# A change to a kernel

A Trainium2 kernel in raw Bass. Each change is traced through the code before it is run; then its result is given, and at the end why.

## The inputs

From the reference program:

~~~python
D_MODEL = 1024
BATCH = 1
SEQ = 2048
DEPTH = 1
ATTN_HEADS = 8
ATTN_KV_HEADS = 2
ATTN_HEAD_DIM = 64
Q_PER_KV = ATTN_HEADS // ATTN_KV_HEADS
WINDOW = 128
ATTN_BLOCK = WINDOW
ATTN_WIDTH = ATTN_HEADS * ATTN_HEAD_DIM
KV_WIDTH = ATTN_KV_HEADS * ATTN_HEAD_DIM
HGRN_HEADS = 4
HGRN_KEY_DIM = 128
HGRN_VAL_DIM = 128
HGRN_WIDTH = HGRN_HEADS * HGRN_VAL_DIM
HGRN_KEY_WIDTH = HGRN_HEADS * HGRN_KEY_DIM
HGRN_CHUNK = 32
MIX_WIDTH = ATTN_WIDTH + HGRN_WIDTH
IN_SPLITS = [ATTN_WIDTH, KV_WIDTH, KV_WIDTH, HGRN_KEY_WIDTH, HGRN_KEY_WIDTH, HGRN_WIDTH, HGRN_WIDTH]
IN_WIDTH = sum(IN_SPLITS)
N_GROUPS = 4
EXPERTS_PER_GROUP = 8
N_EXPERTS = N_GROUPS * EXPERTS_PER_GROUP
TOP_K = 2
EXPERT_FF = D_MODEL // 4
NORM_EPS = 1e-6
NEG_INF = -1e30
CHUNK = 64
N_LEFT_CHUNKS = 8
BAND = (N_LEFT_CHUNKS + 1) * CHUNK
A_HEADS = 8
A_HEAD_DIM = 64
A_WIDTH = A_HEADS * A_HEAD_DIM
REL_CLIP = 256
B_HEADS = 8
B_HEAD_DIM = 64
B_WIDTH = B_HEADS * B_HEAD_DIM
IDX_HEADS = 8
IDX_DIM = 32
def setup_inputs(seed=0):
    out = dict(first_inputs(seed))
    for name, value in second_inputs(seed + 1).items():
        if name != "x":
            out[name + "_2"] = value
    return out
def setup_inputs(seed=0):
    import zlib
    import numpy as np
    out = dict(_drawn_inputs(seed))
    spreads = {}
    factors = {'ln1_pre': 4.233,
     'ln1_post': 4.482,
     'ln2_post': 8.0,
     'attn_sinks': 3.5,
     'attn_out_norm': 5.726,
     'hgrn_lb': 8.0,
     'hgrn_out_norm': 7.426,
     'b_router_group': 8.0,
     'b_router_expert': 5.827,
     'norm_gain_2': 5.774,
     'b_merge_2': 8.0,
     'rel_bias_2': 8.0}
    for name, (base, spread) in spreads.items():
        noise = np.random.default_rng([zlib.crc32(name.encode()), seed]).standard_normal(out[name].shape)
        drawn = base * np.exp(spread * noise) if base else spread * noise
        out[name] = __import__('jax').numpy.asarray(drawn.astype(out[name].dtype))
    for name, factor in factors.items():
        out[name] = (out[name] * factor).astype(out[name].dtype)
    return out
~~~

## The kernel

This version passes the check below. Parts that the changes do not touch are left out, as marked.

~~~python
import math
from contextlib import ExitStack, contextmanager
import numpy as np
import concourse.bass as bass
from concourse import mybir
F32 = mybir.dt.float32
F32R = mybir.dt.float32r
I32 = mybir.dt.int32
U32 = mybir.dt.uint32
ALU = mybir.AluOpType
ACT = mybir.ActivationFunctionType
AX = mybir.AxisListType
P = 128
T = 2048
D = 1024
KD = D // P
NB = T // P
EPS = 1e-6
NEG = -1e30
GONE = -3e38
AH, AKV, HD = 8, 2, 64
# ... lines 22 to 32 left out
BH = 8
IH, ID = 8, 32
TOPK = 256
ROPE = 24
W2 = dict(qa=0, ka=512, va=1024, ga=1536, qb=2048, kb=2560, vb=2624, gb=2688, iq=3200, ik=3456, iw=3488, za=3496, zb=4520)
IN2 = 5544
C_ID, C_TRI, C_AFTER, C_BEFORE, C_ONES, C_CHUNK = range(6)
# ... lines 40 to 59 left out
    rope = np.concatenate(angles(8) + angles(4), axis=1).astype(np.float32)
    j = np.arange(BAND)[None, :]
    lo = r[:, None] < CW
# ... lines 63 to 71 left out
    def sem(name):
        held.append(nc.alloc_semaphore(f"{stage}_{name}"))
        return held[-1]
# ... lines 75 to 77 left out
def pairs(eng, n, body):
    with eng.Fori(0, n // 2 - 1) as j:
        for u in range(2):
            body(2 * j + u, u, j + 1, False)
    body(n - 2, 0, n // 2, False)
    body(n - 1, 1, n // 2, True)
def settle(g, eng):
    eng.sem_inc(g.tick, 1)
# ... lines 86 to 102 left out
def overlapped(eng, n, step, ring=2):
    step((0, 0, 1), None)
    with eng.Fori(0, n // ring - 1) as j:
        for m in range(1, ring + 1):
            step((ring * j + m, m % ring, j + 1 + m // ring), (ring * j + m - 1, m - 1, j + 1))
    for i in range(n - ring + 1, n):
        step((i, i % ring, i // ring + 1), (i - 1, (i - 1) % ring, (i - 1) // ring + 1))
    step(None, (n - 1, (n - 1) % ring, n // ring))
def stage_front(nc, g):
# ... lines 112 to 116 left out
    STEPS = range(-1, NB + 1)
# ... lines 118 to 146 left out
    with ExitStack() as x:
        sb = lambda n, s, d=F32: x.enter_context(nc.sbuf_tensor(n, s, d))
        sem = x.enter_context(semaphores(nc, "front"))
# ... lines 150 to 158 left out
        xb = sb("f_x", [P, 4, D])
        junk = sb("f_junk", [P, D])
# ... lines 161 to 165 left out
        qT = sb("f_qT", [P, 2, PAIRS, P])
        kT = sb("f_kT", [P, 3, P])
# ... lines 168 to 177 left out
        at = mixin[:, 0:AW]
# ... lines 179 to 188 left out
        half = sb("f_half", [P, AH])
# ... lines 190 to 195 left out
        sm = sb("f_small", [P, 20, AH])
# ... lines 197 to 204 left out
        MX, NM, L, ES, RL, SSA, MSA, RSA, SSH, MSH, RSH, SSW, MSW, RSW, SSX, MSX, RSX, SS1, MS1, RS1 = range(20)
        done = {n: sem(f"{n}_done") for n in "xt cum mt w0 w1 g0 g1 g2 g3 g4 g5 td in kv oh ht rt qk tp pv md gr".split()}
# ... lines 207 to 215 left out
        x_loaded = [sem(f"x_loaded_{n}") for n in range(4)]
        win_loaded = [sem(f"win_loaded_{n}") for n in range(2)]
        wa_loaded = [sem(f"ada_loaded_{n}") for n in range(4)]
        wi = g.w_in[0].rearrange("(k p) n -> p k n", p=P)
# ... lines 220 to 229 left out
        with nc.Block() as block:
# ... lines 231 to 718 left out
            def _(v):
# ... lines 720 to 785 left out
                def residual(b):
                    v.wait_ge(rsw, b + 1)
                    v.wait_ge(done["mt"], b + 1)
                    for n in range(2):
                        c = slice(n * 512, (n + 1) * 512)
                        last = V.scalar_tensor_tensor(out=mixin[:, c], in0=ring(f"w{n}", b)[:, :], scalar=sm[:, RSW, 0:1], in1=g.gate[:, 0, c], op0=ALU.mult, op1=ALU.mult)
                    last.then_inc(read["w"], 1)
                    v.drain()
                    V.tensor_tensor(xb[:, b % 4, :], mixin[:], xb[:, b % 4, :], ALU.add).then_inc(x1_ready, 1)
# ... lines 795 to 809 left out
                def update(b):
                    v.wait_ge(done["kv"], b + 1)
                    for j in range(NCH):
                        nxt = state(b, j + 1) if j + 1 < NCH else state(b + 1, 0)
                        for h in range(HH):
                            c = slice(h * HK, (h + 1) * HK)
                            last = V.scalar_tensor_tensor(out=nxt[:, c], in0=state(b, j)[:, c], scalar=dec[:, NCH * h + j:NCH * h + j + 1],
# ... lines 817 to 842 left out
                def mixed(b):
# ... lines 844 to 846 left out
                    for h in range(HH):
                        c = slice(h * HK, (h + 1) * HK)
                        last = V.scalar_tensor_tensor(out=mixin[:, AW + h * HK:AW + (h + 1) * HK], in0=ring("oh", b)[:, c], scalar=sm[:, RSH, h:h + 1],
# ... lines 850 to 855 left out
                    V.tensor_tensor(g.logits[:, b, :], ring("rt", b)[:, 0:NG + NE], br[:], ALU.add).then_inc(read["rt"], 1)
# ... lines 857 to 1021 left out
def stage_experts(nc, g):
    LANES, PHASES = 2, 3
    STREAMS = LANES * PHASES
    TURNS = NS // STREAMS
    STEPS = NS // LANES
    RING = 3
    SKIP = 2 * NE * P
    PLACE, IN_ORDER, STREAM, TURN, LANE, ROW, STEP, OUT = range(8)
    with ExitStack() as x:
        sb = lambda n, s, d=F32: x.enter_context(nc.sbuf_tensor(n, s, d))
        sem = x.enter_context(semaphores(nc, "experts"))
# ... lines 1033 to 1035 left out
        xT = sb("e_rowsT", [P, KD, P])
# ... lines 1037 to 1039 left out
        ys = sb("e_out", [P, RING, D])
# ... lines 1041 to 1050 left out
        at = sb("e_at", [P, 8, 2 * NB])
# ... lines 1052 to 1058 left out
        px = x.enter_context(nc.psum_tensor("e_px", [P, 2, 512], F32))
        ph = x.enter_context(nc.psum_tensor("e_ph", [P, 2, 512], F32))
        pa = x.enter_context(nc.psum_tensor("e_pa", [P, 512], F32))
        py = x.enter_context(nc.psum_tensor("e_py", [P, 2, 512], F32))
# ... lines 1063 to 1066 left out
        xT_done, xT_read, up_done, sig_done, act_ready, aT_done, aT_read, down_done, y_read = map(
            sem, "rows_turned rows_read up_done sig_done act_ready act_turned act_read down_done out_read".split())
        gu_loaded, d_loaded = ([sem(f"{n}_{u}") for u in range(STREAMS)] for n in ("gateup_loaded", "down_loaded"))
        gathered, stored = ([sem(f"{n}_{u}") for u in range(RING)] for n in ("gathered", "stored"))
        stream = lambda t, lane: PHASES * lane + t % PHASES
        lane_cols = lambda lane: slice(lane * SLOT, (lane + 1) * SLOT)
        with nc.Block() as block:
            @block.sync
            def _(sp):
                for t in range(STEPS):
                    sp.wait_ge(y_read, 2 * t + 2)
                    sp.dma_start(g.ys[t * P:(t + 1) * P, :], ys[:, t % RING, :]).then_inc(stored[t % RING], 16)
                for u in range(RING):
                    sp.wait_ge(stored[u], 16 * (STEPS // RING))
            @block.gpsimd
            def _(pool):
                def load(w, into, t, lane, loaded):
                    slot = stream(t, lane) * TURNS + t // PHASES
                    pool.indirect_dma_start(out=into, out_offset=None, in_=w,
                                            in_offset=bass.IndirectOffsetOnAxis(ap=load_at[:, slot:slot + 1], axis=0),
                                            bounds_check=NE * P - 1, oob_is_err=False).then_inc(loaded[stream(t, lane)], 16)
# ... lines 1088 to 1100 left out
                def gather(t):
                    if t >= RING:
                        pool.wait_ge(xT_done, t - RING + 1)
                        settle(g, pool)
                    pool.indirect_dma_start(out=xg[:, t % RING, :], out_offset=None, in_=g.xn2[:, :],
                                            in_offset=bass.IndirectOffsetOnAxis(ap=ids[:, t:t + 1], axis=0)).then_inc(gathered[t % RING], 16)
# ... lines 1107 to 1124 left out
            def _(pe):
# ... lines 1126 to 1191 left out
            def _(act):
                act.wait_ge(group_arg, 1)
                nc.scalar.activation(gt[:], gt[:], ACT.Exp).then_inc(group_exp, 1)
                act.wait_ge(pair_arg, 1)
                nc.scalar.activation(gw[:, 1, :], gw[:, 1, :], ACT.Exp).then_inc(pair_exp, 1)
                for t in range(STEPS + 1):
                    if t < STEPS:
                        act.wait_ge(up_done, t + 1)
                        if t:
                            act.wait_ge(act_ready, t)
                        nc.scalar.activation(sg[:], ph[:, t % 2, 0:FF], ACT.Sigmoid).then_inc(sig_done, 1)
                    if t:
                        u = (t - 1) % RING
                        if t > RING:
                            act.wait_ge(stored[u], 16 * ((t - 1) // RING))
                        for n in range(2):
                            act.wait_ge(down_done, 2 * (t - 1) + n + 1)
                            nc.scalar.activation(ys[:, u, n * 512:(n + 1) * 512], py[:, n, :], ACT.Copy).then_inc(y_read, 1)
            @block.vector
            def _(v):
# ... lines 1212 to 1228 left out
                V.tensor_scalar(n_wide[:], g.square[0:NE, C_ONES, :], n_col[:, 0:1], None, ALU.mult).then_inc(slots_ready, 1)
# ... lines 1230 to 1272 left out
                for n in range(2):
                    c = slice(n * NB, (n + 1) * NB)
                    V.tensor_tensor(in_step[:, n, :, :], bc(at[:, STEP, c], STEPS), over_blocks(count_up[:, 0:STEPS], STEPS), ALU.is_equal)
                    V.tensor_tensor(in_row[n], bc(at[:, ROW, c], P), over_blocks(count_up, P), ALU.is_equal)
                    v.drain()
                    V.tensor_tensor(in_step[:, n, :, :], in_step[:, n, :, :], bc(token, STEPS), ALU.mult).then_inc(found, 1)
                V.scalar_tensor_tensor(out=at[:, OUT, :], in0=at[:, STEP, :], scalar=float(P), in1=at[:, ROW, :], op0=ALU.mult, op1=ALU.add)
                v.drain()
                for n in range(2):
                    V.tensor_copy(g.route[:, :, n], at[:, OUT, n * NB:(n + 1) * NB])
                v.wait_ge(ids_done, 1)
                V.tensor_copy(ids[:], px[:, 1, 0:STEPS])
# ... lines 1285 to 1287 left out
                V.tensor_tensor(gt[:], g.logits[:, :, 0:NG], bc(mg[:], NG), ALU.subtract).then_inc(group_arg, 1)
                V.tensor_tensor(gw[:, 1, :], g.top[:, 1, :], g.top[:, 0, :], ALU.subtract).then_inc(pair_arg, 1)
# ... lines 1290 to 1298 left out
                V.tensor_copy(g.route[:, :, 2].bitcast(F32), gw[:, 3, :])
                V.tensor_tensor(g.route[:, :, 3].bitcast(F32), gw[:, 3, :], gw[:, 1, :], ALU.mult)
                def evac_rows(t):
                    v.wait_ge(xT_done, t + 1)
                    for k in range(KD):
                        last = V.tensor_scalar(xT[:, k, :], px[:, k // 4, (k % 4) * P:(k % 4 + 1) * P], g.scale[:, 1, k:k + 1], g.shift[:, 1, k:k + 1], ALU.mult, ALU.add)
                    last.then_inc(xT_read, 1)
                evac_rows(0)
                for t in range(STEPS + 1):
                    if t:
                        v.wait_ge(aT_done, t)
                        if t >= 2:
                            v.wait_ge(down_done, 2 * (t - 1))
                        V.tensor_copy(aT[:], pa[:, 0:2 * P].rearrange("p (k t) -> p k t", k=2)).then_inc(aT_read, 1)
                    if t < STEPS:
                        v.wait_ge(sig_done, t + 1)
                        if t:
                            v.wait_ge(aT_done, t)
                        V.tensor_tensor(ac[:], ph[:, t % 2, 0:FF], sg[:], ALU.mult)
                        v.drain()
                        V.tensor_tensor(ac[:], ph[:, t % 2, FF:], ac[:], ALU.mult).then_inc(act_ready, 1)
                    if t + 1 < STEPS:
                        evac_rows(t + 1)
# ... lines 1322 to 1507 stand in the diff
    UNITS = [(t, c) for t in range(TG) for c in range(len(LATE))]
    BLOCKS = list(range(2, NB))
    WIDE = [P * (i + 1) for i in BLOCKS]
    AT = [sum(WIDE[:b]) for b in range(len(BLOCKS) + 1)]
    CHUNKS = [[512] * (n // 512) + [n % 512] * (n % 512 > 0) for n in WIDE]
    DOTS = [(b, h, c) for b in range(len(BLOCKS)) for h in range(IH) for c in range(len(CHUNKS[b]))]
    FIRST = [sum(IH * len(w) for w in CHUNKS[:b]) for b in range(len(BLOCKS) + 1)]
    DB, RB, WB, OB = 6, 6, 4, 4
    NBL = len(BLOCKS)
    def program():
        order, credit, dots = [], 0.0, 0
        for n, (t, c) in enumerate(UNITS):
            natural = LATE[c][0] == "va"
            for m in range(4 * KD if natural else KD):
                order.append(("product", n, m))
                if n >= 2:
                    credit += 0.375 if natural else 1.5
                while credit >= 1.0 and dots < len(DOTS):
                    order.append(("dot", dots, 0))
                    dots, credit = dots + 1, credit - 1.0
            order.append(("end", n, 0))
        return order
    ORDER = program()
    with ExitStack() as x:
        sb = lambda n, s, d=F32: x.enter_context(nc.sbuf_tensor(n, s, d))
        sem = x.enter_context(semaphores(nc, "late"))
        xT = sb("l_xT", [P, 2, KD, 512])
# ... lines 1535 to 1538 left out
        iq = sb("l_q", [P, 2, IH, P])
        qs = sb("l_q_parts", [P, 2, IH, P])
        iw = sb("l_iw", [P, NB, IH])
# ... lines 1542 to 1546 left out
        bit, least, trial, enough = (sb(f"l_{n}", [P, NBL], I32) for n in ("bit", "least", "trial", "enough"))
        count, floor = (sb(f"l_{n}", [P, NBL]) for n in ("count", "floor"))
        pd = [x.enter_context(nc.psum_tensor(f"l_dot{n}", [P, 512], F32)) for n in range(DB)]
        pu = [x.enter_context(nc.psum_tensor(f"l_unit{n}", [P, 512], F32)) for n in range(2)]
        (bm_loaded, iw_loaded, mask_loaded, k_loaded, k_head, k_ready, q_head, q_ready, dot, relu, acc, done, read, zeroed, zero_stored, pen_ready, pen_stored) = map(
            sem, ("bmerge_loaded iw_loaded mask_loaded ik_loaded k_head k_parts_ready q_head q_parts_ready dot_done relu_done accumulated "
                  "unit_done unit_read zeroed zero_stored penalty_ready penalty_stored").split())
        xT_loaded, q_loaded = ([sem(f"{n}_{u}") for u in range(2)] for n in ("xT_loaded", "iq_loaded"))
        w_loaded = [sem(f"w_loaded_{u}") for u in range(WB)]
        stored = [sem(f"stored_{u}") for u in range(OB)]
        wi = g.w_in_2[0].rearrange("(k p) n -> p k n", p=P)
        score = lambda b: sc[:, AT[b]:AT[b + 1]]
        with nc.Block() as block:
            @block.sync
            def _(sp):
                def load_w(n):
                    at = LATE[UNITS[n][1]][1]
                    sp.dma_start(w[:, n % WB, :, :], wi[:, :, at:at + P]).then_inc(w_loaded[n % WB], 16)
                def load_x(t):
                    sp.dma_start(xT[:, t % 2, :, :], g.xn3T.rearrange("(k p) t -> p k t", p=P)[:, :, t * 512:(t + 1) * 512]).then_inc(xT_loaded[t % 2], 16)
# ... lines 1567 to 1571 left out
                for n, (t, c) in enumerate(UNITS):
# ... lines 1573 to 1579 left out
                    cols = slice(t * 512, (t + 1) * 512)
# ... lines 1581 to 1586 left out
                    else:
                        dst = {"qa": g.qa2T, "ga": g.sgaT, "gb": g.sgbT, "za": g.gzT, "zb": g.gzT[D:2 * D, :]}[name]
                        sp.dma_start(dst[rows, cols], o).then_inc(stored[n % OB], 16)
# ... lines 1590 to 1592 left out
            def _(pool):
                for n in range(4):
                    pool.dma_start(ik[n * ID:(n + 1) * ID, :], g.ikT[:, :]).then_inc(k_loaded, 16)
                def load_q(b):
                    for n in range(4):
                        pool.dma_start(iq[n * ID:(n + 1) * ID, b % 2, :, :],
                                       g.iqT.rearrange("(h d) t -> d h t", d=ID)[:, :, BLOCKS[b] * P:(BLOCKS[b] + 1) * P]).then_inc(q_loaded[b % 2], 16)
# ... lines 1600 to 1611 left out
                for b in range(NBL):
                    pool.wait_ge(q_head, b + 1)
                    part = qs[64:P, b % 2, :, :]
                    nc.gpsimd.tensor_tensor(part.bitcast(F32R), iq[64:P, b % 2, :, :], part, ALU.subtract).then_inc(q_ready, 1)
# ... lines 1616 to 1624 left out
            def _(pe):
                def product(n, m):
                    t, c = UNITS[n]
                    if m == 0:
                        pe.wait_ge(w_loaded[n % WB], 16 * (n // WB + 1))
# ... lines 1630 to 1659 left out
            def _(act):
# ... lines 1661 to 1676 left out
                def evacuate(n):
                    name, _, cc = LATE[UNITS[n][1]]
# ... lines 1679 to 1701 left out
            def _(v):
# ... lines 1703 to 1710 left out
                for d, (b, h, c) in enumerate(DOTS):
                    n = CHUNKS[b][c]
                    cols = sc[:, AT[b] + c * 512:AT[b] + c * 512 + n]
                    gain = iw[:, BLOCKS[b], h:h + 1]
# ... lines 1715 to 1758 left out
def stage_attend(nc, g, banded):
    name = "banded" if banded else "sparse"
    NH = 8
    PAIRS = NH // 2
    KW = BAND if banded else T
    TILES = [min(BAND // P, i + 1) if banded else i + 1 for i in range(NB)]
# ... lines 1765 to 1768 left out
    STEPS = [(i, p) for i in range(NB) for p in range(PAIRS)]
# ... lines 1770 to 1788 left out
    with ExitStack() as x:
        sb = lambda n, s, d=F32: x.enter_context(nc.sbuf_tensor(f"{name}_{n}", s, d))
        sem = x.enter_context(semaphores(nc, name))
# ... lines 1792 to 1803 left out
        gate = sb("gate", [P, 2, 4, P])
# ... lines 1805 to 1808 left out
        L = sb("sums", [P, 2, NH])
# ... lines 1810 to 1815 left out
        const, qk, s_read, m_ready, p_ready, tp, pt_read, pv, inverse, rows_done, rows_read, y_ready, bias_ready, ext_stored, rows_stored = map(
# ... lines 1817 to 1825 left out
        with nc.Block() as block:
            @block.sync
            def _(sp):
                src = g.ka2T if banded else g.kbT
# ... lines 1830 to 1840 left out
                def load_q(i):
                    u, cols = i % 2, slice(i * P, (i + 1) * P)
# ... lines 1843 to 1870 left out
            def _(pool):
                for i in range(NB):
                    u = i % 2
                    pool.wait_ge(q_loaded[u], 32 * (i // 2 + 1))
                    if i >= 2:
                        pool.wait_ge(qk, first[i - 1])
                    settle(g, pool)
                    head(nc.gpsimd, q_parts[0][:, u, :, :], q[:, u, :, :])
                    pool.drain()
                    rest(nc.gpsimd, q_parts[1][:, u, :, :], q[:, u, :, :], q_parts[0][:, u, :, :]).then_inc(q_ready, 1)
            @block.tensor
            def _(pe):
                def scores(i, h, c):
# ... lines 1884 to 1891 left out
                    at = P * (i + 1 - TILES[i]) + 512 * c
# ... lines 1893 to 1908 left out
                def turn(i, p, c, m):
                    n, h = turned(i, p, c, m), 2 * p + m
                    if c == 0:
                        pe.wait_ge(p_ready, NH * i + h + 1)
                    free_bank(n + i)
                    for k in range(WIDTHS[i][c] // P):
                        mm = nc.tensor.transpose(bt[t_bank(n)][:, k * P:(k + 1) * P], Pb[:, h % PB, c * 512 + k * P:c * 512 + (k + 1) * P], g.square[:, C_ID, :])
                    mm.then_inc(tp, 1)
# ... lines 1917 to 1956 left out
            def _(act):
# ... lines 1958 to 1972 left out
                def probs(i, h):
# ... lines 1974 to 1979 left out
                    nc.scalar.activation(Pb[:, h % PB, 0:keys], S[:, h % 2, 0:keys], ACT.Exp, bias=mx[:, h % 2, 7:8],
                                         accum_out=L[:, i % 2, h:h + 1]).then_inc(p_ready, 1)
# ... lines 1982 to 2008 left out
            def _(v):
# ... lines 2010 to 2020 left out
                def rowmax(i, h):
# ... lines 2022 to 2025 left out
                    for c, w in enumerate(WIDTHS[i]):
# ... lines 2027 to 2029 left out
                        at = KW - P * TILES[i] + c * 512 if banded else c * 512
# ... lines 2031 to 2071 left out
        sb = lambda n, s, d=F32: x.enter_context(nc.sbuf_tensor(n, s, d))
        sem = x.enter_context(semaphores(nc, "output"))
# ... lines 2074 to 2077 left out
        xb = sb("o_x", [P, 2, D])
        mer = sb("o_merged", [P, 2, 2, KD, P])
        r = sb("o_res", [P, 2, D])
        junk = sb("o_junk", [P, D])
        sm = sb("o_small", [P, 4])
        half = sb("o_half", [P, 1])
        pb = [x.enter_context(nc.psum_tensor(f"o_branch{n}", [P, 512], F32)) for n in range(4)]
        po = [x.enter_context(nc.psum_tensor(f"o_out{n}", [P, 512], F32)) for n in range(2)]
        w_loaded, half_ready, br, br_read, merged, out_done, out_read, res, ssq, msq, rs, freed, front_free = map(
            sem, "w_loaded half_ready branch_done branch_read merged out_done out_read residual sum_squares mean_square rs_ready loads_free front_free".split())
        loaded, x_loaded, stored = ([sem(f"{n}_{u}") for u in range(2)] for n in ("loaded", "x_loaded", "stored"))
        with nc.Block() as block:
            @block.sync
            def _(sp):
                sp.dma_start(fg[:], g.final_norm_gain_2.rearrange("(o n) -> o n", o=1).to_broadcast([P, D])).then_inc(w_loaded, 16)
                def load(i, u, uses, last):
                    sp.wait_ge(front_free, i + 1)
                    cols = bass.ds(i * P, P)
                    for n, src in enumerate((g.yaT, g.ybT)):
                        sp.dma_start(y[:, u, n, :, :], src.rearrange("(k p) t -> p k t", p=P)[:, :, cols]).then_inc(loaded[u], 16)
                    sp.dma_start(gz[:, u, :, :], g.gzT.rearrange("(k p) t -> p k t", p=P)[:, :, cols]).then_inc(loaded[u], 16)
                    sp.wait_ge(freed, i + 1)
                    sp.dma_start(xb[:, u, :], g.x2[cols, :]).then_inc(x_loaded[u], 16)
                pairs(sp, NB, load)
            @block.gpsimd
            def _(pool):
                nc.gpsimd.memset(half[:], -0.5).then_inc(half_ready, 1)
                pool.wait_ge(half_ready, 1)
                def step(f, t):
                    if t:
                        i, u, uses = t
                        pool.wait_ge(msq, i + 1)
                        nc.gpsimd.tensor_tensor(sm[:, 2:3], sm[:, 1:2], half[:], ALU.pow).then_inc(rs, 1)
                    if f:
                        i, u, uses = f
                        pool.wait_ge(br_read, 4 * i + 8)
                        nc.gpsimd.tensor_tensor(mer[:, u, 0, :, :], mer[:, u, 0, :, :], mer[:, u, 1, :, :], ALU.add).then_inc(merged, 1)
                overlapped(pool, NB, step)
# ... lines 2116 to 2130 left out
                def step(f, t):
                    if f:
                        branches(*f)
                    if t:
                        i, u, uses = t
                        pe.wait_ge(merged, i + 1)
                        for n in range(2):
                            pe.wait_ge(out_read, 2 * i + n + 1)
                            for k in range(KD):
                                mm = nc.tensor.matmul(po[n][:, :], mer[:, u, 0, k, :], wo[:, k, n * 512:(n + 1) * 512], start=(k == 0), stop=(k == KD - 1))
                            mm.then_inc(out_done, 1)
                overlapped(pe, NB, step)
            @block.scalar
            def _(act):
                for u in range(2):
                    act.sem_inc(stored[u], 16)
                def step(f, t):
                    if t:
                        i, u, uses = t
                        act.wait_ge(res, 3 * i + 2)
                        nc.scalar.activation(junk[:], r[:, u, :], ACT.Square, accum_out=sm[:, 0:1]).then_inc(ssq, 1)
                        act.wait_ge(res, 3 * i + 3)
                        act.dma_start(g.out[0, bass.ds(i * P, P), :], r[:, u, :]).then_inc(stored[u], 16)
                overlapped(act, NB, step)
                for u in range(2):
                    act.wait_ge(stored[u], 16 * (NB // 2 + 1))
# ... lines 2157 to 2195 left out
        sb = lambda n, s, d=F32: x.enter_context(nc.sbuf_tensor(n, s, d))
        g.square = sb("square", [P, 6, P])
        g.scale = sb("norm_scale", [P, 2, KD])
        g.shift = sb("norm_shift", [P, 2, KD])
        g.gate = sb("gate_rows", [P, 2, D])
        g.tick = x.enter_context(nc.semaphore("tick"))
        g.logits = sb("logits", [P, NB, NG + NE])
        g.route = sb("route", [P, NB, 4], I32)
# ... lines 2204 to 2237 left out
~~~

## The check

Each version is built for the chip and then run in the instruction-level simulator with its race detector on. The run must end, and the outputs must be finite and agree with the reference within bounds. A version can fail by a data race, a semaphore race, a deadlock, NaN or inf, wrong values, a read of memory that it has not written, or a refusal by the build. The simulator fills memory that was never written with NaN and refuses most reads of bytes that still belong to an earlier tile. The race detector takes semaphore waits and drains, with what follows from them, as order. Queue order serves between TensorE's matmuls and transposes, except in the row-tile case below; on another engine it does not order a compute instruction's write after an earlier compute instruction's read, whatever the distance. It also counts as data races, when nothing orders them, two engines on one PSUM bank and 32-partition quadrant, reads included; two matmuls from different row tiles of one tiling mode into one bank and quadrant; and two Pool instructions in which different Q7 cores both read or both write the same 16 partitions, the cores being counted from each operand's start partition. A wait on an engine's compute instruction covers its earlier compute instructions. Most reads of SBUF or PSUM bytes last written under another tensor's name are refused, padding included.

## Change 1, to the kernel above

~~~diff
--- before.py
+++ after.py
@@ -1322,186 +1322,246 @@
 def stage_combine(nc, g):
     NW = BH * HD + 2 * HD + IH * ID + ID + IH
     CB = BH * HD + 2 * HD
+    HALF = ((0, 512), (512, NW))
+    RING = 4
     with ExitStack() as x:
         sb = lambda n, s, d=F32: x.enter_context(nc.sbuf_tensor(n, s, d))
         sem = x.enter_context(semaphores(nc, "combine"))
         w = sb("b_w", [P, KD, NW])
         ng = sb("b_gain", [P, KD])
-        rt = sb("b_route", [P, 2, 4], I32)
-        y1 = sb("b_y1", [P, 2, D])
-        y2 = sb("b_y2", [P, 2, D])
-        xb = sb("b_x", [P, 2, D])
-        rope = sb("b_rope", [P, 2, ROPE])
+        to_rows = sb("b_to_rows", [P, 2, NB], U32)
+        y1 = sb("b_y1", [P, RING, D])
+        y2 = sb("b_y2", [P, RING, D])
+        xb = sb("b_x", [P, RING, D])
+        rope = sb("b_rope", [P, NB, ROPE])
         junk = sb("b_junk", [P, D])
-        x2 = sb("b_x2", [P, 2, D])
         xn = sb("b_xn", [P, 2, D])
         xT = sb("b_xT", [P, 2, KD, P])
         nat = sb("b_nat", [P, 2, NW])
         rot = sb("b_rot", [P, 4, 9, 8])
         qT = sb("b_qT", [P, 2, 4, P])
         kT = sb("b_kT", [P, 2, 4, P])
-        sm = sb("b_small", [P, 8])
+        sm = sb("b_small", [P, 2, 8])
         half = sb("b_half", [P, 1])
         px = x.enter_context(nc.psum_tensor("b_px", [P, 2, 512], F32))
-        pp = x.enter_context(nc.psum_tensor("b_pp", [P, 2, 512], F32))
+        pp = [x.enter_context(nc.psum_tensor(f"b_pp{u}", [P, 2, 512], F32)) for u in range(2)]
         pq = x.enter_context(nc.psum_tensor("b_pq", [P, 2, 512], F32))
-        names = ("w_loaded half_ready route_ready gather_free y_ready ssy_ready msy_ready rsy_ready x2_ready ssx_ready msx_ready rsx_ready xn_ready "
-                 "xT_done xT_ready proj_done nat_ready rotated heads_done heads_read").split()
-        s = {n: sem(n) for n in names}
-        loaded, gathered, stored_f, stored_t = ([sem(f"{n}_{u}") for u in range(2)] for n in ("block_loaded", "block_gathered", "front_stored", "tail_stored"))
+        (gain_loaded, rope_loaded, half_ready, rows_ready, y_ready, ssy, msy, rsy, x2_ready, ssx, msx, rsx, xn_ready, xT_done, xT_ready, proj_done,
+         nat_ready, rotated, heads_done, heads_ready) = map(sem, (
+             "gain_loaded rope_loaded half_ready rows_ready y_ready ssy msy rsy x2_ready ssx msx rsx xn_ready xT_done xT_ready proj_done "
+             "nat_ready rotated heads_done heads_ready").split())
+        x_loaded, gathered, x2_stored = ([sem(f"{n}_{u}") for u in range(RING)] for n in ("x_loaded", "gathered", "x2_stored"))
+        w_loaded = [sem(f"w_loaded_{n}") for n in range(2)]
+        xT_stored, heads_stored = ([sem(f"{n}_{u}") for u in range(2)] for n in ("xT_stored", "heads_stored"))
+        SSY, MSY, RSY, SSX, MSX, RSX = range(6)
+        small = lambda i, n: sm[:, i % 2, n:n + 1]
+        STEPS = range(-3, NB + 2)
+        inside = lambda i: 0 <= i < NB
         with nc.Block() as block:
             @block.sync
             def _(sp):
-                sp.dma_start(ng[:], g.norm_gain_2[0, :].rearrange("(k p) -> p k", p=P), allow_slow_non_contiguous=True).then_inc(s["w_loaded"], 16)
+                def load(i):
+                    if i >= RING:
+                        sp.wait_ge(x2_stored[i % RING], 16 * (i // RING))
+                    sp.dma_start(xb[:, i % RING, :], g.x1[i * P:(i + 1) * P, :]).then_inc(x_loaded[i % RING], 16)
+                load(0)
                 wi = g.w_in_2[0].rearrange("(k p) n -> p k n", p=P)
-                sp.dma_start(w[:, :, 0:CB], wi[:, :, W2["qb"]:W2["qb"] + CB]).then_inc(s["w_loaded"], 16)
-                sp.dma_start(w[:, :, CB:], wi[:, :, W2["iq"]:W2["iq"] + NW - CB]).then_inc(s["w_loaded"], 16)
-                def load(i, u, uses, last):
-                    sp.wait_ge(s["gather_free"], i + 1)
-                    sp.dma_start(xb[:, u, :], g.x1[bass.ds(i * P, P), :]).then_inc(loaded[u], 16)
-                    sp.dma_start(rope[:, u, :], g.c_rope[bass.ds(i * P, P), :]).then_inc(loaded[u], 16)
-                pairs(sp, NB, load)
-            @block.gpsimd
-            def _(pool):
-                nc.gpsimd.memset(half[:], -0.5).then_inc(s["half_ready"], 1)
-                pool.wait_ge(s["half_ready"], 1)
-                def gather(i, u):
-                    pool.wait_ge(s["route_ready"], i + 1)
-                    settle(g, pool)
-                    for n, y in enumerate((y1, y2)):
-                        pool.indirect_dma_start(out=y[:, u, :], out_offset=None, in_=g.ys[:, :],
-                                                in_offset=bass.IndirectOffsetOnAxis(ap=rt[:, u, n:n + 1].bitcast(U32), axis=0)).then_inc(gathered[u], 16)
-                def step(f, t):
-                    if f:
-                        i, u, uses = f
-                        if not isinstance(i, int) or i < NB - 1:
-                            gather(i + 1, 1 - u)
-                        pool.wait_ge(s["msy_ready"], i + 1)
-                        nc.gpsimd.tensor_tensor(sm[:, 1:2], sm[:, 0:1], half[:], ALU.pow).then_inc(s["rsy_ready"], 1)
-                        pool.wait_ge(s["msx_ready"], i + 1)
-                        nc.gpsimd.tensor_tensor(sm[:, 3:4], sm[:, 2:3], half[:], ALU.pow).then_inc(s["rsx_ready"], 1)
-                gather(0, 0)
-                overlapped(pool, NB, step)
-            @block.tensor
-            def _(pe):
-                pe.wait_ge(s["w_loaded"], 48)
-                def step(f, t):
-                    if t:
-                        i, u, uses = t
-                        pe.wait_ge(s["xn_ready"], i + 1)
-                        for k in range(KD):
-                            mm = nc.tensor.transpose(px[:, k // 4, (k % 4) * P:(k % 4 + 1) * P], xn[:, u, k * P:(k + 1) * P], g.square[:, C_ID, :])
-                        mm.then_inc(s["xT_done"], 1)
-                        pe.wait_ge(s["xT_ready"], i + 1)
-                        for n, (c0, c1) in enumerate(((0, 512), (512, NW))):
-                            for k in range(KD):
-                                mm = nc.tensor.matmul(pp[:, n, 0:c1 - c0], xT[:, u, k, :], w[:, k, c0:c1], start=(k == 0), stop=(k == KD - 1))
-                            mm.then_inc(s["proj_done"], 1)
-                        pe.wait_ge(s["rotated"], i + 1)
-                        pe.wait_ge(s["heads_read"], i + 1)
-                        for c in range(4):
-                            nc.tensor.transpose(pq[:, 0, c * P:(c + 1) * P], nat[:, u, c * P:(c + 1) * P], g.square[:, C_ID, :])
-                        nc.tensor.transpose(pq[0:HD, 1, 0:P], nat[:, u, BH * HD:BH * HD + HD], g.square[:, C_ID, :])
-                        for c in range(2):
-                            nc.tensor.transpose(pq[:, 1, (c + 1) * P:(c + 2) * P], nat[:, u, CB + c * P:CB + (c + 1) * P], g.square[:, C_ID, :])
-                        nc.tensor.transpose(pq[0:ID, 1, 3 * P:4 * P], nat[:, u, CB + 2 * P:CB + 2 * P + ID], g.square[:, C_ID, :]).then_inc(s["heads_done"], 1)
-                overlapped(pe, NB, step)
-            @block.scalar
-            def _(act):
-                def step(f, t):
-                    if f:
-                        i, u, uses = f
-                        act.wait_ge(s["y_ready"], i + 1)
-                        nc.scalar.activation(junk[:], y1[:, u, :], ACT.Square, accum_out=sm[:, 0:1]).then_inc(s["ssy_ready"], 1)
-                        act.wait_ge(s["x2_ready"], i + 1)
-                        nc.scalar.activation(junk[:], x2[:, u, :], ACT.Square, accum_out=sm[:, 2:3]).then_inc(s["ssx_ready"], 1)
-                        act.wait_ge(s["rsx_ready"], i + 1)
-                        act.wait_ge(s["xT_done"], i + 1)
-                        nc.scalar.activation(xn[:, u, :], x2[:, u, :], ACT.Copy, scale=sm[:, 3:4]).then_inc(s["xn_ready"], 1)
-                        act.dma_start(g.x2[bass.ds(i * P, P), :], x2[:, u, :]).then_inc(stored_f[u], 16)
-                    if t:
-                        i, u, uses = t
-                        act.wait_ge(stored_t[u], 112 * uses)
-                        act.wait_ge(s["proj_done"], 2 * i + 1)
-                        nc.scalar.activation(nat[:, u, 0:512], pp[:, 0, :], ACT.Copy)
-                        act.wait_ge(s["proj_done"], 2 * i + 2)
-                        nc.scalar.activation(nat[:, u, 512:NW - IH], pp[:, 1, 0:NW - 512 - IH], ACT.Copy)
-                        nc.scalar.activation(nat[:, u, NW - IH:NW], pp[:, 1, NW - 512 - IH:NW - 512], ACT.Copy, scale=IH ** -0.5 * ID ** -0.5).then_inc(s["nat_ready"], 1)
-                        act.wait_ge(s["heads_done"], i + 1)
-                        nc.scalar.activation(qT[:, u, :, :], pq[:, 0, :].rearrange("p (c t) -> p c t", c=4), ACT.Copy, scale=HD ** -0.5)
-                        nc.scalar.activation(kT[:, u, 1:3, :], pq[:, 1, P:3 * P].rearrange("p (c t) -> p c t", c=2), ACT.Copy)
-                        nc.scalar.activation(kT[0:HD, u, 0, :], pq[0:HD, 1, 0:P], ACT.Copy)
-                        nc.scalar.activation(kT[0:ID, u, 3, :], pq[0:ID, 1, 3 * P:4 * P], ACT.Copy).then_inc(s["heads_read"], 1)
-                        act.wait_ge(s["heads_read"], i + 2)
-                        cols = bass.ds(i * P, P)
-                        for dst, src in ((g.xn3T.rearrange("(k p) t -> p k t", p=P)[:, :, cols], xT[:, u, :, :]),
-                                         (g.qbT.rearrange("(k p) t -> p k t", p=P)[:, :, cols], qT[:, u, :, :]),
+                sp.dma_start(w[:, :, 0:512], wi[:, :, W2["qb"]:W2["qb"] + 512]).then_inc(w_loaded[0], 16)
+                load(1)
+                sp.dma_start(w[:, :, 512:CB], wi[:, :, W2["qb"] + 512:W2["qb"] + CB]).then_inc(w_loaded[1], 16)
+                sp.dma_start(w[:, :, CB:], wi[:, :, W2["iq"]:W2["iq"] + NW - CB]).then_inc(w_loaded[1], 16)
+                load(2)
+                load(3)
+                for s in range(-2, NB + 2):
+                    if inside(s + 2):
+                        i = s + 2
+                        sp.wait_ge(x2_ready, i + 1)
+                        sp.dma_start(g.x2[i * P:(i + 1) * P, :], xb[:, i % RING, :]).then_inc(x2_stored[i % RING], 16)
+                    if inside(s + 1):
+                        i = s + 1
+                        sp.wait_ge(xT_ready, i + 1)
+                        sp.dma_start(g.xn3T.rearrange("(k p) t -> p k t", p=P)[:, :, i * P:(i + 1) * P], xT[:, i % 2, :, :]).then_inc(xT_stored[i % 2], 16)
+                    if RING <= s + 5 < NB:
+                        load(s + 5)
+                    if inside(s - 2):
+                        i, u = s - 2, s % 2
+                        cols = slice(i * P, (i + 1) * P)
+                        sp.wait_ge(heads_ready, i + 1)
+                        for dst, src in ((g.qbT.rearrange("(k p) t -> p k t", p=P)[:, :, cols], qT[:, u, :, :]),
                                          (g.kbT[:, cols], kT[0:HD, u, 0, :]),
                                          (g.iqT.rearrange("(k p) t -> p k t", p=P)[:, :, cols], kT[:, u, 1:3, :]),
                                          (g.ikT[:, cols], kT[0:ID, u, 3, :]),
                                          (g.vb[cols, :], nat[:, u, BH * HD + HD:CB]),
                                          (g.iw[cols, :], nat[:, u, NW - IH:NW])):
-                            act.dma_start(dst, src).then_inc(stored_t[u], 16)
-                overlapped(act, NB, step)
+                            sp.dma_start(dst, src).then_inc(heads_stored[u], 16)
+                for u in range(RING):
+                    sp.wait_ge(x2_stored[u], 16 * (NB // RING))
                 for u in range(2):
-                    act.wait_ge(stored_f[u], 16 * (NB // 2 + 1))
-                    act.wait_ge(stored_t[u], 16 * 7 * (NB // 2 + 1))
+                    sp.wait_ge(xT_stored[u], 16 * (NB // 2))
+                    sp.wait_ge(heads_stored[u], 16 * 6 * (NB // 2))
+            @block.gpsimd
+            def _(pool):
+                nc.gpsimd.memset(half[:], -0.5).then_inc(half_ready, 1)
+                pool.wait_ge(half_ready, 1)
+                pool.wait_ge(rows_ready, 1)
+                settle(g, pool)
+                def gather(i):
+                    if i >= RING:
+                        pool.wait_ge(ssy, i - RING + 1)
+                        pool.wait_ge(x2_ready, i - RING + 1)
+                        settle(g, pool)
+                    for n, y in enumerate((y1, y2)):
+                        pool.indirect_dma_start(out=y[:, i % RING, :], out_offset=None, in_=g.ys[:, :],
+                                                in_offset=bass.IndirectOffsetOnAxis(ap=to_rows[:, n, i:i + 1], axis=0)).then_inc(gathered[i % RING], 16)
+                for i in range(RING):
+                    gather(i)
+                for s in STEPS:
+                    if inside(s + 1):
+                        pool.wait_ge(msx, s + 2)
+                        nc.gpsimd.tensor_tensor(small(s + 1, RSX), small(s + 1, MSX), half[:], ALU.pow).then_inc(rsx, 1)
+                    if inside(s + 2):
+                        pool.wait_ge(msy, s + 3)
+                        nc.gpsimd.tensor_tensor(small(s + 2, RSY), small(s + 2, MSY), half[:], ALU.pow).then_inc(rsy, 1)
+                    if RING <= s + 5 < NB:
+                        gather(s + 5)
+            @block.tensor
+            def _(pe):
+                def turn(i):
+                    pe.wait_ge(xn_ready, i + 1)
+                    if i:
+                        pe.wait_ge(xT_ready, i)
+                    for k in range(KD):
+                        mm = nc.tensor.transpose(px[:, k // 4, (k % 4) * P:(k % 4 + 1) * P], xn[:, i % 2, k * P:(k + 1) * P], g.square[:, C_ID, :])
+                    mm.then_inc(xT_done, 1)
+                def project(i, n):
+                    c0, c1 = HALF[n]
+                    if i == 0:
+                        pe.wait_ge(w_loaded[n], 32 if n else 16)
+                    pe.wait_ge(xT_ready, i + 1)
+                    if i >= 2:
+                        pe.wait_ge(nat_ready, i - 1)
+                    for k in range(KD):
+                        mm = nc.tensor.matmul(pp[i % 2][:, n, 0:c1 - c0], xT[:, i % 2, k, :], w[:, k, c0:c1], start=(k == 0), stop=(k == KD - 1))
+                    mm.then_inc(proj_done, 1)
+                def turn_heads(i):
+                    u = i % 2
+                    pe.wait_ge(rotated, i + 1)
+                    if i:
+                        pe.wait_ge(heads_ready, i)
+                    for c in range(4):
+                        nc.tensor.transpose(pq[:, 0, c * P:(c + 1) * P], nat[:, u, c * P:(c + 1) * P], g.square[:, C_ID, :])
+                    nc.tensor.transpose(pq[0:HD, 1, 0:P], nat[:, u, BH * HD:BH * HD + HD], g.square[:, C_ID, :])
+                    for c in range(2):
+                        nc.tensor.transpose(pq[:, 1, (c + 1) * P:(c + 2) * P], nat[:, u, CB + c * P:CB + (c + 1) * P], g.square[:, C_ID, :])
+                    nc.tensor.transpose(pq[0:ID, 1, 3 * P:4 * P], nat[:, u, CB + 2 * P:CB + 2 * P + ID], g.square[:, C_ID, :]).then_inc(heads_done, 1)
+                for s in STEPS:
+                    if inside(s):
+                        project(s, 0)
+                    if inside(s + 1):
+                        turn(s + 1)
+                    if inside(s):
+                        project(s, 1)
+                    if inside(s - 1):
+                        turn_heads(s - 1)
+            @block.scalar
+            def _(act):
+                act.dma_start(rope[:], g.c_rope.rearrange("(b p) n -> p b n", p=P)).then_inc(rope_loaded, 16)
+                act.dma_start(ng[:], g.norm_gain_2[0, :].rearrange("(k p) -> p k", p=P), allow_slow_non_contiguous=True).then_inc(gain_loaded, 16)
+                def natural(i):
+                    u = i % 2
+                    act.wait_ge(proj_done, 2 * i + 2)
+                    if i >= 2:
+                        act.wait_ge(heads_stored[u], 16 * 6 * (i // 2))
+                    nc.scalar.activation(nat[:, u, 0:512], pp[u][:, 0, :], ACT.Copy)
+                    nc.scalar.activation(nat[:, u, 512:NW - IH], pp[u][:, 1, 0:NW - 512 - IH], ACT.Copy)
+                    nc.scalar.activation(nat[:, u, NW - IH:NW], pp[u][:, 1, NW - 512 - IH:NW - 512], ACT.Copy, scale=IH ** -0.5 * ID ** -0.5).then_inc(nat_ready, 1)
+                def norm(i):
+                    act.wait_ge(rsx, i + 1)
+                    if i >= 2:
+                        act.wait_ge(xT_done, i - 1)
+                    nc.scalar.activation(xn[:, i % 2, :], xb[:, i % RING, :], ACT.Copy, scale=small(i, RSX)).then_inc(xn_ready, 1)
+                def heads(i):
+                    u = i % 2
+                    act.wait_ge(heads_done, i + 1)
+                    nc.scalar.activation(qT[:, u, :, :], pq[:, 0, :].rearrange("p (c t) -> p c t", c=4), ACT.Copy, scale=HD ** -0.5)
+                    nc.scalar.activation(kT[:, u, 1:3, :], pq[:, 1, P:3 * P].rearrange("p (c t) -> p c t", c=2), ACT.Copy)
+                    nc.scalar.activation(kT[0:HD, u, 0, :], pq[0:HD, 1, 0:P], ACT.Copy)
+                    nc.scalar.activation(kT[0:ID, u, 3, :], pq[0:ID, 1, 3 * P:4 * P], ACT.Copy).then_inc(heads_ready, 1)
+                def square(what, ready, i, n, done):
+                    act.wait_ge(ready, i + 1)
+                    act.drain()
+                    nc.scalar.activation(junk[:], what[:, i % RING, :], ACT.Square, accum_out=small(i, n)).then_inc(done, 1)
+                for s in STEPS:
+                    if inside(s - 1):
+                        natural(s - 1)
+                    if inside(s + 1):
+                        norm(s + 1)
+                    if inside(s - 2):
+                        heads(s - 2)
+                    if inside(s + 2):
+                        square(y1, y_ready, s + 2, SSY, ssy)
+                        square(xb, x2_ready, s + 2, SSX, ssx)
             @block.vector
             def _(v):
                 V = nc.vector
-                v.sem_inc(s["gather_free"], 2)
-                v.sem_inc(s["heads_read"], 1)
-                v.sem_inc(s["xT_done"], 2)
-                for u in range(2):
-                    v.sem_inc(stored_t[u], 112)
-                    v.sem_inc(stored_f[u], 16)
-                v.wait_ge(s["w_loaded"], 48)
-                def fetch_route(i, u):
-                    V.tensor_copy(rt[:, u, :], g.route[:, bass.ds(i, 1), :].rearrange("p o n -> p (o n)")).then_inc(s["route_ready"], 1)
-                def step(f, t):
-                    if t:
-                        i, u, uses = t
-                        v.wait_ge(s["xT_done"], i + 3)
-                        v.wait_ge(stored_t[u], 112 * uses)
-                        for k in range(KD):
-                            last = V.tensor_scalar(xT[:, u, k, :], px[:, k // 4, (k % 4) * P:(k % 4 + 1) * P], ng[:, k:k + 1], None, ALU.mult)
-                        last.then_inc(s["xT_ready"], 1)
-                    if f:
-                        i, u, uses = f
-                        if not isinstance(i, int) or i < NB - 1:
-                            fetch_route(i + 1, 1 - u)
-                        v.wait_ge(gathered[u], 32 * uses)
-                        V.tensor_scalar(y1[:, u, :], y1[:, u, :], rt[:, u, 2:3].bitcast(F32), None, ALU.mult)
+                for n in range(2):
+                    last = V.tensor_copy(to_rows[:, n, :], g.route[:, :, n].bitcast(U32))
+                last.then_inc(rows_ready, 1)
+                def results(i):
+                    u = i % RING
+                    v.wait_ge(gathered[u], 32 * (i // RING + 1))
+                    V.tensor_scalar(y1[:, u, :], y1[:, u, :], g.route[:, i, 2:3].bitcast(F32), None, ALU.mult)
+                    v.drain()
+                    V.scalar_tensor_tensor(out=y1[:, u, :], in0=y2[:, u, :], scalar=g.route[:, i, 3:4].bitcast(F32), in1=y1[:, u, :],
+                                           op0=ALU.mult, op1=ALU.add).then_inc(y_ready, 1)
+                def mean(i, ready, n, done):
+                    v.wait_ge(ready, i + 1)
+                    V.tensor_scalar(small(i, n + 1), small(i, n), 1.0 / D, EPS, ALU.mult, ALU.add).then_inc(done, 1)
+                def residual(i):
+                    u = i % RING
+                    v.wait_ge(rsy, i + 1)
+                    V.scalar_tensor_tensor(out=y2[:, u, :], in0=y1[:, u, :], scalar=small(i, RSY), in1=g.gate[:, 1, :], op0=ALU.mult, op1=ALU.mult)
+                    v.drain()
+                    v.wait_ge(x_loaded[u], 16 * (i // RING + 1))
+                    V.tensor_tensor(xb[:, u, :], y2[:, u, :], xb[:, u, :], ALU.add).then_inc(x2_ready, 1)
+                def gain(i):
+                    v.wait_ge(xT_done, i + 1)
+                    if i == 0:
+                        v.wait_ge(gain_loaded, 16)
+                    if i >= 2:
+                        v.wait_ge(proj_done, 2 * (i - 2) + 2)
+                        v.wait_ge(xT_stored[i % 2], 16 * (i // 2))
+                    for k in range(KD):
+                        last = V.tensor_scalar(xT[:, i % 2, k, :], px[:, k // 4, (k % 4) * P:(k % 4 + 1) * P], ng[:, k:k + 1], None, ALU.mult)
+                    last.then_inc(xT_ready, 1)
+                def rotate(i):
+                    u = i % 2
+                    v.wait_ge(nat_ready, i + 1)
+                    if i == 0:
+                        v.wait_ge(rope_loaded, 16)
+                    for at, dh, r, c in ((0, HD, 8, 0), (CB, ID, 4, 16)):
+                        q = nat[:, u, at:at + 9 * dh].rearrange("p (h d) -> p h d", d=dh)
+                        lo, hi = q[:, :, 0:r], q[:, :, r:2 * r]
+                        cos, sin = (rope[:, i, c + k * r:c + k * r + r].unsqueeze(1).to_broadcast([P, 9, r]) for k in range(2))
+                        for n, (a_, b_) in enumerate(((lo, cos), (hi, sin), (hi, cos), (lo, sin))):
+                            V.tensor_tensor(rot[:, n, :, 0:r], a_, b_, ALU.mult)
                         v.drain()
-                        V.scalar_tensor_tensor(out=y1[:, u, :], in0=y2[:, u, :], scalar=rt[:, u, 3:4].bitcast(F32), in1=y1[:, u, :],
-                                               op0=ALU.mult, op1=ALU.add).then_inc(s["y_ready"], 1)
-                        v.wait_ge(s["ssy_ready"], i + 1)
-                        V.tensor_scalar(sm[:, 0:1], sm[:, 0:1], 1.0 / D, EPS, ALU.mult, ALU.add).then_inc(s["msy_ready"], 1)
-                        v.wait_ge(s["rsy_ready"], i + 1)
-                        v.wait_ge(stored_f[u], 16 * uses)
-                        V.scalar_tensor_tensor(out=x2[:, u, :], in0=y1[:, u, :], scalar=sm[:, 1:2], in1=g.gate[:, 1, :], op0=ALU.mult, op1=ALU.mult)
+                        V.tensor_tensor(lo, rot[:, 0, :, 0:r], rot[:, 1, :, 0:r], ALU.subtract)
+                        V.tensor_tensor(hi, rot[:, 2, :, 0:r], rot[:, 3, :, 0:r], ALU.add)
                         v.drain()
-                        v.wait_ge(loaded[u], 32 * uses)
-                        V.tensor_tensor(x2[:, u, :], x2[:, u, :], xb[:, u, :], ALU.add).then_inc(s["x2_ready"], 1)
-                        v.wait_ge(s["ssx_ready"], i + 1)
-                        V.tensor_scalar(sm[:, 2:3], sm[:, 2:3], 1.0 / D, EPS, ALU.mult, ALU.add).then_inc(s["msx_ready"], 1)
-                    if t:
-                        i, u, uses = t
-                        v.wait_ge(s["nat_ready"], i + 1)
-                        for at, dh, r, c in ((0, HD, 8, 0), (CB, ID, 4, 16)):
-                            q = nat[:, u, at:at + 9 * dh].rearrange("p (h d) -> p h d", d=dh)
-                            lo, hi = q[:, :, 0:r], q[:, :, r:2 * r]
-                            cos, sin = (rope[:, u, c + k * r:c + k * r + r].unsqueeze(1).to_broadcast([P, 9, r]) for k in range(2))
-                            for n, (a_, b_) in enumerate(((lo, cos), (hi, sin), (hi, cos), (lo, sin))):
-                                V.tensor_tensor(rot[:, n, :, 0:r], a_, b_, ALU.mult)
-                            v.drain()
-                            V.tensor_tensor(lo, rot[:, 0, :, 0:r], rot[:, 1, :, 0:r], ALU.subtract)
-                            V.tensor_tensor(hi, rot[:, 2, :, 0:r], rot[:, 3, :, 0:r], ALU.add)
-                            v.drain()
-                        v.drain().then_inc(s["rotated"], 1)
-                        v.sem_inc(s["gather_free"], 1)
-                fetch_route(0, 0)
-                overlapped(v, NB, step)
+                    v.drain().then_inc(rotated, 1)
+                for s in STEPS:
+                    if inside(s + 1):
+                        mean(s + 1, ssx, SSX, msx)
+                    if inside(s - 1):
+                        rotate(s - 1)
+                    if inside(s + 2):
+                        results(s + 2)
+                    if inside(s + 1):
+                        gain(s + 1)
+                    if inside(s + 2):
+                        mean(s + 2, ssy, SSY, msy)
+                        residual(s + 2)
 LATE = [(name, W2[name] + c * P, c) for name, n in (("qa", 4), ("ka", 4), ("va", 4), ("ga", 4), ("gb", 4), ("za", 8), ("zb", 8)) for c in range(n)]
 def stage_late(nc, g):
     TG = T // 512
~~~

### Trace

1. Hunks in `stage_combine`, in order.
   - `HALF`, `RING = 4` added.
   - `rt` and `x2` dropped; `to_rows` [P,2,16] added; `y1`, `y2`, `xb` go to 4 slots; `rope` holds all 16 blocks; `sm` gets 2 slots.
   - `pp` becomes two 2-bank tensors.
   - Semaphores renamed and split by slot.
   - sync: straight loads, plus all stores with lags.
   - gpsimd: gathers 4 ahead, two `pow` per step.
   - tensor: `project`/`turn`/`turn_heads`.
   - scalar: `natural`/`norm`/`heads`/`square`, two small loads.
   - vector: `results`/`mean`/`residual`/`gain`/`rotate`; the initial `sem_inc` credits go.

2. Space. PSUM: `px` 2 + `pp` 4 + `pq` 2 = 8 banks, exactly the 8 the Trainium skill gives in its PSUM page. `stage_late` also takes 6 + 2 = 8 single-bank tensors, so no lasting bank is held. SBUF: the three rings add 24 KiB, `x2` gives back 8 KiB, `rope` adds 1344 B, for about 17.4 KiB growth. The stage's printed tensors come to about 118 KB per partition (`w` is 8·936·4 = 29952 B, the rings 49152 B). The globals printed are about 14 KB; some are unseen, but the distance to 208 KiB is wide.

3. Names and weights. The unpack has 20 targets and the string 20 words. `w[:, :, 0:512]` takes qb; `512:CB` takes 128 columns from 2560 (kb, vb); `CB:` takes 296 columns from 3200, ending at 3496 (iq, ik, iw). `project(0,0)` waits 16 and `project(0,1)` waits 32 for two loads. Every column read is written.

4. Route indices: is `to_rows` ready and of the right type? Both sides of the `tensor_copy` are U32, with small row numbers. `last.then_inc(rows_ready, 1)` covers the earlier copy; Pool waits it and settles before the first gather.

5. Gather ring. `gather(4)` runs at s = -1, and waits `ssy >= 1` and `x2_ready >= 1`. Users of slot 0: `results(0)` on Vector, the ACT square of `y1`, and `residual(0)`, which reads `y1`, writes `y2`, drains and reads `y2` into the instruction that increments `x2_ready`. All are covered. At i = 15 the waits are 12 and 12, block 11. `gathered[u]` gets 32 per block and `results` waits `32 * (i // RING + 1)`; the next pair on that semaphore is issued only after that block was consumed, so no partial count can meet the wait.

6. `xb` ring: could a load overwrite block i-4 while ACT still normalises from it? `load(s+5)` waits only `x2_stored`, which covers the store. But in the same step sync earlier waits `xT_ready >= s+2`, that is block s+1 = i-4. That increment follows `xT_done`, which follows `xn_ready` of block s+1, which is `norm(s+1)`, later on ACT than the square of `xb`. For s from -1 to 10, s+1 runs 0 to 11, always inside, so the wait is always present. Count: `load(4)` needs 16, one store to slot 0, issued at s = -2.

7. `sm` slots, reused after two blocks.
   - SSY(i): ACT waits `y_ready` of i, from `results(i)` at Vector step i-2; Vector's read `mean(i-2)` was at step i-4.
   - MSY(i): Vector had waited `rsy` of i-2 in `residual`.
   - RSY(i): Pool waits `msy(i)`, after `residual(i-2)`.
   - SSX(i): ACT waits `x2_ready(i)` at Vector step i-2, after `mean(i-2, ssx)` at step i-3.
   - MSX(i): the reader is Pool's `rsx(i-2)`; Vector waits `ssx(i)`, issued on ACT after `norm(i-2)` waited that `rsx`.
   - RSX(i): Pool waits `msx(i)`, behind the same `ssx(i)`, which covers `norm(i-2)`.

   Each column has its chain. `junk` is written twice per step on ACT; `act.drain()` stands before each square.

8. `xT`, `xn`, `px`. `gain(2)` waits `proj_done >= 2` and `xT_stored[0] >= 16`, both users of slot 0. `turn(i)` waits `xT_ready >= i`, so `px` has been read by Vector. `norm(2)` waits `xT_done >= 1`. `proj_done` rises in order on TensorE: (s,0), then (s,1), with only `turn(s+1)` into other banks between. No accumulation group shares a bank with another open one.

9. `pp`, `pq`, `nat`. `project(i)` waits `nat_ready >= i-1`, the read of block i-2, in the same `pp[u]`. `natural(i)` waits `2 * i + 2`, both halves, so ACT does not touch a bank being written. `turn_heads(i)` waits `heads_ready >= i`. `natural(2)` waits `heads_stored[0] >= 96` = 6 stores; those followed `heads_ready` of block 0, hence TensorE's reads and the rotation. `heads(2)` rewrites `qT`, `kT` slot 0 after that same wait on ACT. Stores read only kT parts that `heads` wrote.

10. `rotate`: is the read of `lo` ordered before its overwrite, and `rot` before reuse? Drains stand after the four products, after the two combines, and the last `v.drain().then_inc(rotated, 1)` ends the block. V columns 576 to 640 lie outside both rotated ranges. `rope` (16 cos/sin of 8, 8 of 4 = 24) is waited once, at i = 0, after its one full load.

11. Vector chains within a block. `results` drains between its two `y1` instructions. `residual` follows a wait on `ssy` and `rsy`, both after `y_ready`, so its read of `y1` and write of `y2` come after `results`. It drains before reading `y2`.

12. Deadlock: a middle step s = 5.
    - Vector `mean(6, ssx)` needs the ACT step-4 square, after Vector `residual(6)` at step 4.
    - `rotate(4)` needs `natural(4)`, first in ACT step 5, needing TensorE step 4 and `heads_stored` of block 2, issued by sync at step 4 after `x2_ready` of 6, `xT_ready` of 5 and `heads_ready` of 2 (ACT step 4).
    - `results(7)` needs the gather from Pool step 2.
    - `gain(6)` needs `turn(6)`, after `project(5,0)`; its `norm(6)` needs Pool `rsx(6)`, fed by the `mean` first in this Vector step.
    - `mean(7, ssy)` needs ACT `heads(3)`, whose `turn_heads(3)` is TensorE step 4 and needs `rotate(3)`, Vector step 4; then the square of `y1`, after `results(7)`.
    - `residual(7)` needs Pool `rsy(7)`, after `rsx(6)`.

    No cycle. First trip s = -2: only block 0 `results`, `mean`, `residual`, both squares; all gathers and loads were issued without slot waits. Last, s = 17: `heads(15)` needs `turn_heads(15)` at step 16, and sync stores block 15. End waits: 64 per `x2_stored`, 128 per `xT_stored`, 768 per `heads_stored`; 4, 8 and 48 DMAs of 16 each match.

13. Weighing. No removed credit leaves an unmet wait, and every slot reuse has a chain. The arithmetic is unchanged apart from the placement of the sum in `xb`. The riskiest new access is the load over `xb` while ACT may read it; sync's `sp.wait_ge(xT_ready, i + 1)` just before closes it. What remains is unseen space. The forecast is a pass.

Verdict before the run: it passes the check (chance of passing: 88 in 100).

### Result

The version passed the check.

## Why change 1 passed

A near version failed with a semaphore race:

~~~text
SemaphoreRace: PE (I-15659) waits for semaphore $101 combine_w_loaded >= 16, which can be met by SP (I-15231) (incremented it to 16) and also by SP (I-15234) (incremented it to 48): on hardware the wait may pass after either.
~~~

From that version to this one (the hunks that bear on the fault; 2 others are left out):

~~~diff
--- before.py
+++ after.py
@@ -1347,9 +1347,10 @@
         pp = [x.enter_context(nc.psum_tensor(f"b_pp{u}", [P, 2, 512], F32)) for u in range(2)]
         pq = x.enter_context(nc.psum_tensor("b_pq", [P, 2, 512], F32))
-        (w_loaded, gain_loaded, rope_loaded, half_ready, rows_ready, y_ready, ssy, msy, rsy, x2_ready, ssx, msx, rsx, xn_ready, xT_done, xT_ready, proj_done,
+        (gain_loaded, rope_loaded, half_ready, rows_ready, y_ready, ssy, msy, rsy, x2_ready, ssx, msx, rsx, xn_ready, xT_done, xT_ready, proj_done,
          nat_ready, rotated, heads_done, heads_ready) = map(sem, (
-             "w_loaded gain_loaded rope_loaded half_ready rows_ready y_ready ssy msy rsy x2_ready ssx msx rsx xn_ready xT_done xT_ready proj_done "
+             "gain_loaded rope_loaded half_ready rows_ready y_ready ssy msy rsy x2_ready ssx msx rsx xn_ready xT_done xT_ready proj_done "
              "nat_ready rotated heads_done heads_ready").split())
         x_loaded, gathered, x2_stored = ([sem(f"{n}_{u}") for u in range(RING)] for n in ("x_loaded", "gathered", "x2_stored"))
+        w_loaded = [sem(f"w_loaded_{n}") for n in range(2)]
         xT_stored, heads_stored = ([sem(f"{n}_{u}") for u in range(2)] for n in ("xT_stored", "heads_stored"))
         SSY, MSY, RSY, SSX, MSX, RSX = range(6)
@@ -1366,8 +1367,8 @@
                 load(0)
                 wi = g.w_in_2[0].rearrange("(k p) n -> p k n", p=P)
-                sp.dma_start(w[:, :, 0:512], wi[:, :, W2["qb"]:W2["qb"] + 512]).then_inc(w_loaded, 16)
+                sp.dma_start(w[:, :, 0:512], wi[:, :, W2["qb"]:W2["qb"] + 512]).then_inc(w_loaded[0], 16)
                 load(1)
-                sp.dma_start(w[:, :, 512:CB], wi[:, :, W2["qb"] + 512:W2["qb"] + CB]).then_inc(w_loaded, 16)
-                sp.dma_start(w[:, :, CB:], wi[:, :, W2["iq"]:W2["iq"] + NW - CB]).then_inc(w_loaded, 16)
+                sp.dma_start(w[:, :, 512:CB], wi[:, :, W2["qb"] + 512:W2["qb"] + CB]).then_inc(w_loaded[1], 16)
+                sp.dma_start(w[:, :, CB:], wi[:, :, W2["iq"]:W2["iq"] + NW - CB]).then_inc(w_loaded[1], 16)
                 load(2)
                 load(3)
@@ -1437,5 +1437,5 @@
                     c0, c1 = HALF[n]
                     if i == 0:
-                        pe.wait_ge(w_loaded, 48 if n else 16)
+                        pe.wait_ge(w_loaded[n], 32 if n else 16)
                     pe.wait_ge(xT_ready, i + 1)
                     if i >= 2:
~~~

The easiest place to break was the weight load, split so that `project(0, 0)` can start after the first 512 columns. In the near version one semaphore, `w_loaded`, took all three DMAs, and TensorE waited `48 if n else 16`. The message says the wait for 16 "can be met by SP (I-15231)" and also by I-15234, which brought it to 48: a later load's increments can fill the count while the first load is still landing. Likely these are the `0:512` and `CB:` loads.

The DMA page of the Trainium skill states the same hazard: a DMA's 16 increments come from engines that finish independently, so two DMAs in flight on one semaphore make a partial wait unsafe.

The passing version gives `w[:, :, 0:512]` its own `w_loaded[0]`, waited at 16, its full total. The other two loads share `w_loaded[1]`, waited at 32, also the full total, so no subset of increments meets either wait. `pe.wait_ge(w_loaded[n], 32 if n else 16)` keeps it right.

For the x1 ring, `load(4)` follows sync's `sp.wait_ge(xT_ready, i + 1)`, which covers the ACT read in `norm(0)`.

On a chip. No chip run of this version is shown, and a pass in the simulator leaves that open.

The trace in hindsight. Step 3 decided the weight wait: it counted 16 and 32 against one and two loads, though it did not ask whether another DMA's increments could meet the wait; step 5 asked that only for `gathered`. Step 2 rested on left-out lines: other space holders. The pass settles that for the simulator and build only.

To carry over. When a load is split so that a consumer may start on its first part, check that each partial wait has a semaphore whose whole total it awaits, or that every increment it does not count is ordered after the wait or after the increments it counts; a count shared with a later DMA whose increments are ordered after neither proves nothing.
